# A change to a kernel

A Trainium2 kernel in raw Bass. Each change is traced through the code before it is run; then its result is given, and at the end why.

## The inputs

From the reference program:

~~~python
D_MODEL = 1024
BATCH = 1
SEQ = 2048
DEPTH = 1
DEC_BATCH = 1
DEC_SEQ = 64
PAST_LEN = 512
CHUNK = 64
GLA_HEADS = 4
GLA_DK = 64
GLA_DV = 128
GLA_GATE_RANK = 16
GLA_TAU = 16.0
GLA_W = GLA_HEADS * GLA_DV
GLA_KW = GLA_HEADS * GLA_DK
SB_HEADS = 4
SB_DH = 64
SB_W = SB_HEADS * SB_DH
SB_QBLOCK = 128
SB_KBLOCK = 128
CONV_CH = 256
CONV_W = 3
MIX_W = GLA_W + SB_W + CONV_CH
D_FF = 4 * D_MODEL
LN_EPS = 1e-5
DEEPNORM_ALPHA = (2 * DEPTH) ** 0.25
DEEPNORM_BETA = (8 * DEPTH) ** -0.25
SPLITS = (GLA_KW, GLA_KW, GLA_W, GLA_W, GLA_GATE_RANK, SB_W, SB_W, SB_W, CONV_CH, CONV_CH, CONV_CH)
N_IN = GLA_KW * 2 + GLA_W * 2 + GLA_GATE_RANK + SB_W * 3 + CONV_CH * 3
kernel_name = "hymba_gla_stickbreak_shortconv_deepnorm_step"
_drawn_inputs = setup_inputs
def setup_inputs(seed: int = 0) -> dict:
    key = jax.random.key(seed)
    ks = jax.random.split(key, 24)
    def nrm(k, shape, s=1.0):
        return jax.random.normal(k, shape, jnp.float32) * s
    return {
        "x_prompt": nrm(ks[0], (BATCH, SEQ, D_MODEL)),
        "x_sample": nrm(ks[1], (DEC_BATCH, DEC_SEQ, D_MODEL)),
        "cache_sb_k": nrm(ks[2], (DEPTH, DEC_BATCH, PAST_LEN, SB_HEADS, SB_DH)),
        "cache_sb_v": nrm(ks[3], (DEPTH, DEC_BATCH, PAST_LEN, SB_HEADS, SB_DH)),
        "state_gla": nrm(ks[4], (DEPTH, DEC_BATCH, GLA_HEADS, GLA_DK, GLA_DV), 2.0),
        "state_conv": nrm(ks[5], (DEPTH, DEC_BATCH, CONV_W - 1, CONV_CH)),
        "ln_in_g": 1.0 + nrm(ks[6], (D_MODEL,), 0.02),
        "ln_in_b": nrm(ks[7], (D_MODEL,), 0.02),
        "w_in": nrm(ks[8], (DEPTH, D_MODEL, N_IN), D_MODEL ** -0.5),
        "w_gate_up": nrm(ks[9], (DEPTH, GLA_GATE_RANK, GLA_KW), GLA_GATE_RANK ** -0.5),
        "b_gate": nrm(ks[10], (DEPTH, GLA_KW), 0.02),
        "gla_norm_g": 1.0 + nrm(ks[11], (DEPTH, GLA_W), 0.02),
        "conv_w": nrm(ks[12], (DEPTH, CONV_W, CONV_CH), CONV_W ** -0.5),
        "w_out": nrm(ks[13], (DEPTH, MIX_W, D_MODEL), MIX_W ** -0.5 * DEEPNORM_BETA),
        "ln1_g": 1.0 + nrm(ks[14], (DEPTH, D_MODEL), 0.02),
        "ln1_b": nrm(ks[15], (DEPTH, D_MODEL), 0.02),
        "w_up": nrm(ks[16], (DEPTH, D_MODEL, D_FF), D_MODEL ** -0.5),
        "w_down": nrm(ks[17], (DEPTH, D_FF, D_MODEL), D_FF ** -0.5 * DEEPNORM_BETA),
        "ln2_g": 1.0 + nrm(ks[18], (DEPTH, D_MODEL), 0.02),
        "ln2_b": nrm(ks[19], (DEPTH, D_MODEL), 0.02),
    }
def setup_inputs(seed=0):
    import zlib
    import numpy as np
    out = dict(_drawn_inputs(seed))
    spreads = {}
    factors = {'cache_sb_k': 18.695,
     'b_gate': 6.314,
     'gla_norm_g': 23.69,
     'ln1_g': 2.75,
     'ln1_b': 2.758,
     'ln2_g': 8.42,
     'ln2_b': 8.247,
     'cache_sb_v': 3.32,
     'state_conv': 3.028}
    for name, (base, spread) in spreads.items():
        noise = np.random.default_rng([zlib.crc32(name.encode()), seed]).standard_normal(out[name].shape)
        drawn = base * np.exp(spread * noise) if base else spread * noise
        out[name] = __import__('jax').numpy.asarray(drawn.astype(out[name].dtype))
    for name, factor in factors.items():
        out[name] = (out[name] * factor).astype(out[name].dtype)
    return out
~~~

## The kernel

This version passes the check below. Parts that the changes do not touch are left out, as marked.

~~~python
from contextlib import ExitStack
import numpy as np
import concourse.bass as bass
import concourse.mybir as mybir
F32 = mybir.dt.float32
F32R = mybir.dt.float32r
I32 = mybir.dt.int32
ALU = mybir.AluOpType
ACT = mybir.ActivationFunctionType
P = 128
D = 1024
KT = D // P
SEQ, DEC, PAST = 2048, 64, 512
# ... lines 14 to 16 left out
CHUNK = 64
# ... lines 18 to 46 left out
    def sb(self, name, shape, dt=F32):
        return self.stack.enter_context(self.nc.sbuf_tensor(f"{self.tag}_{name}", shape, dt))
# ... lines 49 to 62 left out
def load_row_broadcast(eng, dst, row, sem):
    eng.dma_start(dst, row.rearrange("(o d) -> o d", o=1).to_broadcast([P, D])).then_inc(sem, 16)
# ... lines 65 to 70 left out
def split_product(pe, out, lhs_hi, lhs_lo, rhs_hi, rhs_lo, first, last, skip=False):
    pe.matmul(out, lhs_hi, rhs_hi, start=first, stop=False, skip_group_check=skip)
    pe.matmul(out, lhs_lo, rhs_hi, start=False, stop=False, skip_group_check=skip)
    return pe.matmul(out, lhs_hi, rhs_lo, start=False, stop=last, skip_group_check=skip)
def phase_in(nc, a, x_tile, xn_dram, zt_dram, gv_dram, mixt_dram, ks_dram, vs_dram, wd_dram, k_p, v_p, k_s, v_s, lasting):
    WW = 528
    WSTAGE, OUTS, BANKS = 4, 6, 6
# ... lines 78 to 83 left out
    with s:
# ... lines 85 to 102 left out
        S = s.sem
# ... lines 104 to 200 left out
        for st in order[began:]:
# ... lines 202 to 212 left out
        for st in order:
# ... lines 214 to 346 left out
                        act.dma_start(zt_dram[u["row"]:u["row"] + u["mw"], t:t + n], slot[:u["mw"], :n]).then_inc(sem, 16)
# ... lines 348 to 375 left out
        def _(dve):
            dve.memset(cu[:, :, 0:2], 0.0).then_inc(conv_step, 1)
            for what, *at in order:
# ... lines 379 to 392 left out
                elif what == "norm_b":
# ... lines 394 to 400 left out
                    dve.scalar_tensor_tensor(out=xn[:c, sl, :], in0=xs[:c, sl, :], scalar=mv[:c, sl, 0:1], in1=g_b[:c, :], op0=ALU.subtract, op1=ALU.mult).then_inc(scaled, 1)
                    dve.wait_ge(rstd_done, j + 1)
                    dve.wait_ge(scaled, j + 1)
                    dve.scalar_tensor_tensor(out=xn[:c, sl, :], in0=xn[:c, sl, :], scalar=rstd[:c, sl:sl + 1], in1=b_b[:c, :], op0=ALU.mult, op1=ALU.add).then_inc(normed, 1)
# ... lines 405 to 412 left out
                elif what == "w":
# ... lines 414 to 420 left out
                    if w == 0:
                        dve.wait_ge(small_in, 48)
                        dve.tensor_scalar(gn[:], gn[:], QSCALE, None, ALU.mult).then_inc(gn_scaled, 1)
                elif what == "unit":
# ... lines 425 to 432 left out
                    elif kind == "silu":
# ... lines 434 to 436 left out
                        dve.scalar_tensor_tensor(out=slot, in0=ps[:, :u["n"]], scalar=gn[:, h:h + 1], in1=slot, op0=ALU.mult, op1=ALU.mult).then_inc(d_out, 1)
                    elif kind == "ch":
                        x, o, n_step = u["x"], u["o"], conv_no[i] + 1
                        before = d_no[i] - len(pieces(u))
# ... lines 441 to 450 left out
                        for c, n, at_u in pieces(u):
                            dve.tensor_tensor(cu[:, x, at_u + 2:at_u + 2 + n], ps[:, c:c + n], cy[:, x, o + c:o + c + n], ALU.mult).then_inc(d_out, 1)
# ... lines 453 to 455 left out
                        for c, n, at_u in pieces(u):
# ... lines 457 to 459 left out
                            dve.tensor_scalar(y, cu[:, x, at_u + 2:at_u + 2 + n], cw[:, x, 2:3], None, ALU.mult).then_inc(conv_step, 1)
                            for w in range(2):
                                n_step += 1
                                dve.wait_ge(conv_step, n_step)
                                dve.scalar_tensor_tensor(out=y, in0=cu[:, x, at_u + w:at_u + w + n], scalar=cw[:, x, w:w + 1], in1=y,
                                                         op0=ALU.mult, op1=ALU.add).then_inc(conv_step, 1)
                            n_step += 1
                    elif kind == "cb":
# ... lines 468 to 471 left out
                        for c, cnt, _ in pieces(u):
                            dve.tensor_tensor(outb[:, slot_no[i] % OUTS, c:c + cnt], ps[:, c:c + cnt], cy[:, x, o + c:o + c + cnt], ALU.mult).then_inc(d_out, 1)
# ... lines 474 to 559 left out
        def _(pe):
            pe.wait_ge(ident_loaded, 16)
            for what, *at in order:
                if what == "turn":
# ... lines 564 to 566 left out
                    for q in range(2):
                        if prior[(("turn", j), q)]:
                            pe.wait_ge(*prior[(("turn", j), q)])
                        for k in range(4):
                            mm = pe.transpose(ps_t[:, q, k * P:k * P + c], xn[:c, j % 2, (4 * q + k) * P:(4 * q + k + 1) * P], ident[:c, :c])
                        mm.then_inc(turned, 1)
                elif what == "kturn":
# ... lines 574 to 578 left out
                    for p in range(2):
                        mm = pe.transpose(ps_t[:, q, p * P:p * P + n], outb[:n, slot_no[i] % OUTS, p * P:p * P + P], ident[:n, :n])
                    mm.then_inc(k_turned, 1)
                elif what == "unit":
# ... lines 583 to 588 left out
                    for k in range(KT):
                        if i == by_chunk[gc][0]:
                            pe.wait_ge(wlo_done, KT * gc + k + 1)
                        tok = slice(u["o"], u["o"] + u["n"])
                        hx, lx = xh[:, g % 2, k, tok], xl[:, g % 2, k, tok]
                        if "tile" in u:
                            mm = split_product(pe, ps_m[:u["n"], i % BANKS, :], hx, lx, wh[:, gc % 2, k, :512], wl[:, gc % 2, k, :512], k == 0, k == KT - 1)
                        else:
                            col = slice(u["m0"], u["m0"] + u["mw"])
                            if u["m0"] == 512:
                                pe.matmul(ps_m[:u["mw"], i % BANKS, :u["n"]], wg[:, k, :], hx, start=k == 0, stop=False)
                                mm = pe.matmul(ps_m[:u["mw"], i % BANKS, :u["n"]], wg[:, k, :], lx, start=False, stop=k == KT - 1)
                                continue
                            mm = split_product(pe, ps_m[:u["mw"], i % BANKS, :u["n"]], wh[:, gc % 2, k, col], wl[:, gc % 2, k, col], hx, lx, k == 0, k == KT - 1)
                    mm.then_inc(unit_done, 1)
def phase_gla(nc, a, zt_dram, gv_dram, mixt_dram, lasting):
    GG = [(g * 512, 512) for g in range(SEQ // 512)] + [(SEQ, DEC)]
    NG = len(GG)
    NL = len(LEVELS)
    QSCALE = DK ** -0.5
    EX, VS = 3, 3
    BY_ROWS = 2
    s = Scope(nc, "p2")
    with s:
        ident, ones = s.sb("ident", [P, P]), s.sb("ones", [P, P])
        masks = s.sb("masks", [P, NL * 64 + P])
        starts = s.sb("starts", [P, 512])
        eps = s.sb("eps", [P, 1])
        wgu = s.sb("wgu", [2 * RANK, 256])
        bg = s.sb("bg", [P, 2])
        glow = s.sb("glow", [2 * RANK, 2, 512])
        gq, gk = s.sb("gq", [P, 2, 2, 512]), s.sb("gk", [P, 2, 2, 512])
        gy, ga = s.sb("gy", [P, 2, 512]), s.sb("ga", [P, 2, 512])
        bc = s.sb("bc", [P, 2, 2, 512])
# ... lines 623 to 630 stand in the diff
        kt = s.sb("kt", [P, 2, 256])
        st = s.sb("st", [P, 3, 2, P])
        sq, rn = s.sb("sq", [P, 512]), s.sb("rn", [P, 512])
        on = s.sb("on", [P, 2, 4, P])
        ps_g = s.ps("ps_g", [P, 512])
        ps_l = s.ps("ps_l", [P, 2, 512])
        ps_k = s.ps("ps_k", [P, 512])
        ps_s = s.ps("ps_s", [P, 2, 512])
        ps_o = s.ps("ps_o", [P, 2, 512])
        S = s.sem
        gate_in, consts_in, consts_set = S("gate_in"), S("consts_in"), S("consts_set")
        group_in, gg_in = s.sems("group_in", 2), s.sems("gg_in", 2)
        v_in = s.sems("v_in", VS)
        st_in, st_out = S("st_in"), lasting.states
        gate_mm, gate_y, gate_abs, gate_exp, gate_ln, gate_l, cum_done = (S(n) for n in (
            "gate_mm", "gate_y", "gate_abs", "gate_exp", "gate_ln", "gate_l", "cum_done"))
        eb_done, qs_done = S("eb_done"), S("qs_done")
        ks_arg, ks_exp, ks_done = S("ks_arg"), S("ks_exp"), S("ks_done")
        lev_arg, lev_exp, lev_mul, lev_mm, lev_put, put_a = (S(n) for n in ("lev_arg", "lev_exp", "lev_mul", "lev_mm", "lev_put", "put_a"))
        k_turned, k_out, kv_mm, st_new = S("k_turned"), S("k_out"), S("kv_mm"), S("st_new")
        inter_done, intra_done = S("inter_done"), S("intra_done")
# ... lines 652 to 654 left out
        def level_blocks(g):
            nt = max(1, GG[g][1] // P)
            found = [(li, list(range(nt))) for li in range(NL)]
            return found + [(NL, list(range(x, min(nt, x + 2)))) for x in range(0, nt, 2)]
        tiles, chunks, group_tiles = [], [], []
        for g, (t0, n) in enumerate(GG):
            m = min(P, n)
            group_tiles.append([])
            for i in range(max(1, n // P)):
                cs = list(range(len(chunks), len(chunks) + m // CHUNK))
                chunks += [(len(tiles), x) for x in range(m // CHUNK)]
                group_tiles[g].append(len(tiles))
                tiles.append((g, i, m, cs))
# ... lines 668 to 683 left out
        for g in range(NG):
# ... lines 685 to 695 left out
            for j in group_tiles[g]:
                cs, more = tiles[j][3], j + 1 < len(tiles)
# ... lines 698 to 701 left out
                order += [("intra", j), ("inter", cs[0]), ("state", cs[0])]
                fill()
                if len(cs) > 1:
                    order += [("inter", cs[1]), ("state", cs[1])]
# ... lines 706 to 718 left out
        def before(c):
            return 2 if c == FIRST_STREAM else c % 2
# ... lines 721 to 743 left out
        def halves(x, g, hs, n):
            y = x[:, :, :n].rearrange("p a (b two h) -> p a b two h", two=2, h=hs)
            return y[:, :, :, 0, :], y[:, :, :, 1, :]
        block = s.stack.enter_context(nc.Block())
        def store_tile(sp, j):
            g, i, m, cs = tiles[j]
# ... lines 750 to 753 left out
        def _(sp):
            for x in range(2):
                sp.dma_start(wgu[RANK * x:RANK * x + RANK, :], a["w_gate_up"][0]).then_inc(gate_in, 16)
            for it in order:
                if it[0] == "load":
# ... lines 759 to 763 left out
                    if g >= 2:
                        sp.wait_ge(ks_done, g - 1)
                        sp.wait_ge(lev_mm, last_bank[(g - 2, NL)])
                        sp.wait_ge(qs_done, 2 * (g - 1))
                        sp.wait_ge(gate_mm, 2 * (g - 1))
                    sp.dma_start(glow[:, sl_, :n], zt_dram[Z_GL:Z_GL + 2 * RANK, t0:t0 + n]).then_inc(group_in[sl_], 16)
                    sp.dma_start(gq[:, sl_, :, :n], zt_dram[Z_GQ:Z_GQ + 256, t0:t0 + n].rearrange("(a p) t -> p a t", p=P)).then_inc(group_in[sl_], 16)
# ... lines 771 to 773 left out
                    t0, n = GG[g]
                    sl_ = g % 2
                    sp.dma_start(gg[:, sl_, :, :n], zt_dram[Z_GR:Z_GR + 512, t0:t0 + n].rearrange("(a p) t -> p a t", p=P)).then_inc(gg_in[sl_], 16)
                elif it[0] == "v_in":
                    j = it[1]
                    g, i, m, cs = tiles[j]
                    t = GG[g][0] + i * P
                    if j >= VS:
                        sp.wait_ge(o_mm, j - VS + 1)
                    sp.dma_start(v[:m, j % VS, :], gv_dram[t:t + m, :]).then_inc(v_in[j % VS], 16)
                elif it[0] == "norm":
                    store_tile(sp, it[1])
            sp.wait_ge(st_new, len(chunks))
            sp.dma_start(a["gla_state_p"][0, 0].rearrange("(a two) k v -> (two k) a v", two=2), st[:, FIRST_STREAM % 2, :, :]).then_inc(st_out, 16)
            sp.dma_start(a["gla_state_s"][0, 0].rearrange("(a two) k v -> (two k) a v", two=2), st[:, (FIRST_STREAM + 1) % 2, :, :]).then_inc(st_out, 16)
            sp.wait_ge(st_out, 32)
            for q in range(2):
                sp.wait_ge(on_st[q], 16 * len([j for j in range(len(tiles)) if j % 2 == q]))
        @block.scalar
        def _(act):
            act.preload_act_table_set("natural_log_exp_and_others")
            with nc.allow_non_contiguous_dma(reason="a few values by partition"):
# ... lines 796 to 802 stand in the diff
                    g = at[0]
                    n = GG[g][1]
                    if g:
                        act.wait_ge(cum_done, 2 * g)
                    for p in range(2):
                        act.wait_ge(gate_mm, 2 * g + p + 1)
                        act.activation(gy[:, p, :n], ps_g[:, :n], ACT.Identity, bias=bg[:, p:p + 1]).then_inc(gate_y, 1)
                    act.wait_ge(gate_y, 2 * g + 2)
                    if g:
                        act.wait_ge(gate_l, g)
                    act.activation(ga[:, :, :n], gy[:, :, :n], ACT.Abs).then_inc(gate_abs, 1)
                elif step == "gate_log":
                    g = at[0]
                    n = GG[g][1]
                    act.wait_ge(gate_abs, g + 1)
                    act.activation(ga[:, :, :n], ga[:, :, :n], ACT.Exp, scale=-1.0).then_inc(gate_exp, 1)
                    act.wait_ge(gate_exp, g + 1)
                    act.activation(ga[:, :, :n], ga[:, :, :n], ACT.Ln, bias=1.0).then_inc(gate_ln, 1)
                elif step == "gate_sum":
                    g = at[0]
                    n, q = GG[g][1], g % 2
                    act.wait_ge(cum_done, 2 * (g + 1))
                    if g >= 2:
                        act.wait_ge(st_new, tiles[tiles_before[g - 1]][3][0])
                    act.activation(eb[:, q, :, :n], bc[:, q, :, :n], ACT.Exp, scale=1.0 / TAU).then_inc(eb_done, 1)
                    act.wait_ge(ks_arg, g + 1)
                    act.activation(ksf[:, q, :, :n], ksf[:, q, :, :n], ACT.Exp, scale=1.0 / TAU).then_inc(ks_exp, 1)
                elif step == "level_arg" and at[1] < NL:
                    g, li = at
                    n, x = GG[g][1], lev_no[(g, li)]
                    act.wait_ge(lev_arg, 2 * (x - g + 1))
                    act.activation(ex[:, x % EX, :, :n], ex[:, x % EX, :, :n], ACT.Exp, scale=1.0 / TAU).then_inc(lev_exp, 1)
                elif step == "level_put" and at[1] < BY_ROWS:
                    g, li = at
                    n = GG[g][1]
                    b, w, nt, hs = bank_no[(g, li, 0)], min(P, n), max(1, n // P), LEVELS[li]
                    wo = w // 2
                    if g >= 2 and li == 0:
                        act.wait_ge(o_mm, tiles_before[g - 1])
                    for e in range(2):
                        act.wait_ge(lev_mm, 2 * b + e + 1)
                        dst = att[:, g % 2, e, :nt, :, :w].rearrange("p a h t -> p (a h) t")
                        for x in range(w // (2 * hs)):
                            rows = slice(2 * hs * x, 2 * hs * x + hs)
                            put = act.activation(dst[rows, :, 2 * hs * x + hs:2 * hs * x + 2 * hs],
                                                 ps_l[rows, e, :2 * nt * wo].rearrange("p (x t) -> p x t", x=2 * nt)[:, :, hs * x:hs * x + hs], ACT.Copy)
                        put.then_inc(put_a, 1)
                elif step == "turn":
                    j = at[0]
                    m = tiles[j][2]
                    act.wait_ge(k_turned, j + 1)
                    if j >= 2:
                        act.wait_ge(kv_mm, tiles[j - 2][3][-1] + 1)
                    act.activation(kt[:m, j % 2, :], ps_k[:m, 0:256], ACT.Copy).then_inc(k_out, 1)
                elif step == "squares":
                    j = at[0]
                    m = tiles[j][2]
                    act.wait_ge(o_mm, j + 1)
                    if j:
                        act.wait_ge(n_mm, j)
                    act.activation(sq[:, :4 * m], ps_o[:, j % 2, :4 * m], ACT.Square).then_inc(sq_done, 1)
                elif step == "root":
                    j = at[0]
                    m = tiles[j][2]
                    act.wait_ge(n_mm, j + 1)
                    if j:
                        act.wait_ge(o_norm, j)
                    act.activation(rn[:, :4 * m], ps_g[:, :4 * m], ACT.Ln, scale=QSCALE * QSCALE / DV, bias=eps[:, :]).then_inc(n_ln, 1)
                    act.wait_ge(n_ln, j + 1)
                    act.activation(rn[:, :4 * m], rn[:, :4 * m], ACT.Exp, scale=-0.5).then_inc(n_exp, 1)
        @block.vector
# ... lines 874 to 881 stand in the diff
                    n, q = GG[g][1], g % 2
                    dve.wait_ge(gate_ln, g + 1)
                    dve.scalar_tensor_tensor(out=gy[:, :, :n], in0=gy[:, :, :n], scalar=0.0, in1=ga[:, :, :n], op0=ALU.min, op1=ALU.subtract)\
                       .then_inc(gate_l, 1)
                    dve.wait_ge(gate_l, g + 1)
                    for p in range(2):
                        dve.tensor_tensor_scan(bc[:, q, p, :n], starts[:, :n], gy[:, p, :n], 0.0, ALU.mult, ALU.add).then_inc(cum_done, 1)
                    dve.wait_ge(cum_done, 2 * g + 2)
                    b4 = bc[:, q, :, :n].rearrange("p a (c t) -> p a c t", t=CHUNK)
                    k4 = ksf[:, q, :, :n].rearrange("p a (c t) -> p a c t", t=CHUNK)
                    if g >= 2:
                        dve.wait_ge(k_turned, tiles_before[g - 1])
                    dve.tensor_tensor(k4, b4[:, :, :, CHUNK - 1:CHUNK].to_broadcast([P, 2, n // CHUNK, CHUNK]), b4, ALU.subtract).then_inc(ks_arg, 1)
                elif step == "decay":
                    g = at[0]
                    n, q = GG[g][1], g % 2
                    dve.wait_ge(eb_done, g + 1)
# ... lines 899 to 908 stand in the diff
                    g, li = at
                    n, x, q = GG[g][1], lev_no[(g, li)], g % 2
                    hs = LEVELS[li]
                    b1, b2 = halves(bc[:, q], g, hs, n)
                    e1, e2 = halves(ex[:, x % EX], g, hs, n)
                    cut = b1[:, :, :, hs - 1:hs].to_broadcast([P, 2, n // (2 * hs), hs])
                    if x >= EX:
                        dve.wait_ge(lev_mm, last_bank[lev_by_no[x - EX]])
                    dve.tensor_tensor(e1, cut, b1, ALU.subtract).then_inc(lev_arg, 1)
                    dve.tensor_tensor(e2, b2, cut, ALU.subtract).then_inc(lev_arg, 1)
                elif step == "level_mul" and at[1] < NL:
                    g, li = at
                    n, x, q = GG[g][1], lev_no[(g, li)], g % 2
                    hs = LEVELS[li]
                    dve.wait_ge(lev_exp, x - g + 1)
                    e1, e2 = halves(ex[:, x % EX], g, hs, n)
# ... lines 925 to 936 stand in the diff
                    if g >= 2 and li == BY_ROWS:
                        dve.wait_ge(o_mm, tiles_before[g - 1])
                    for (lj, ts) in level_blocks(g):
                        if lj != li:
                            continue
                        b, w, nt = bank_no[(g, li, ts[0])], min(P, n), len(ts)
                        for e in range(2):
                            dve.wait_ge(lev_mm, 2 * b + e + 1)
                            if li == NL and e == 0:
                                dve.wait_ge(lev_put, put_no[2 * b - 1][1])
                            if li < NL:
                                dst = att[:w, g % 2, e, ts[0]:ts[0] + nt, :, :w].rearrange("p a h t -> p (a h) t")
                                hs, wo = LEVELS[li], w // 2
                                nb = w // (2 * hs)
                                for_pairs = dst.rearrange("p x (b two h) -> p x b two h", two=2, h=hs)[:, :, :, 1, :]
                                data = ps_l[:w, e, :2 * nt * wo].rearrange("p (x b h) -> p x b h", x=2 * nt, h=hs)
                                mk = masks[:w, 64 * li:64 * li + wo].bitcast(I32).rearrange("p (b h) -> p b h", h=hs).unsqueeze(1).to_broadcast([w, 2 * nt, nb, hs])
                            else:
                                for_pairs = att[:w, g % 2, :, ts[0]:ts[0] + nt, e, :w]
                                data = ps_l[:w, e, :2 * nt * w].rearrange("p (x a t) -> p x a t", x=2, a=nt)
                                mk = masks[:w, 64 * NL:64 * NL + w].bitcast(I32).unsqueeze(1).unsqueeze(1).to_broadcast([w, 2, nt, w])
                            dve.copy_predicated(for_pairs, mk, data).then_inc(lev_put, 1)
                elif step == "state":
                    c = at[0]
                    ct, x = chunks[c]
# ... lines 962 to 968 stand in the diff
                        dve.wait_ge(st_new, c)
                        pt, px = chunks[c - 1]
                        if px == len(tiles[pt][3]) - 1:
                            dve.wait_ge(o_mm, pt + 1)
                        else:
                            dve.wait_ge(inter_done, inter_no[c - 1])
                    for p in range(2):
                        ins = dve.scalar_tensor_tensor(out=st[:, (c + 1) % 2, p, :], in0=st[:, before(c), p, :], scalar=eb[:, q, p, end:end + 1],
                                                       in1=ps_s[:, c % 2, P * p:P * p + P], op0=ALU.mult, op1=ALU.add)
                    ins.then_inc(st_new, 1)
                elif step == "norm":
                    j = at[0]
                    g, i, m, cs = tiles[j]
                    q = g % 2
                    dve.wait_ge(n_exp, j + 1)
                    dve.wait_ge(gg_in[q], 16 * (g // 2 + 1))
                    if j >= 2:
                        dve.wait_ge(on_st[j % 2], 16 * (j // 2))
                    dve.tensor_tensor(on[:, j % 2, :, :m], ps_o[:, j % 2, :4 * m].rearrange("p (h t) -> p h t", h=4),
                                      rn[:, :4 * m].rearrange("p (h t) -> p h t", h=4), ALU.mult).then_inc(o_norm, 1)
                    dve.wait_ge(o_norm, j + 1)
                    dve.tensor_tensor(on[:, j % 2, :, :m], on[:, j % 2, :, :m], gg[:, q, :, i * P:i * P + m], ALU.mult).then_inc(o_gate, 1)
        @block.tensor
        def _(pe):
            pe.wait_ge(gate_in, 48)
            gates_seen = tiles_seen = 0
            for step, *at in order:
                if step == "gate":
                    g = at[0]
                    n = GG[g][1]
                    pe.wait_ge(group_in[g % 2], 48 * (g // 2 + 1))
                    for p in range(2):
                        if gates_seen:
                            pe.wait_ge(gate_y, gates_seen)
                        if tiles_seen:
                            pe.wait_ge(n_ln, tiles_seen)
                        pe.matmul(ps_g[:, :n], wgu[:, P * p:P * p + P], glow[:, g % 2, :n], start=True, stop=True).then_inc(gate_mm, 1)
                        gates_seen += 1
                elif step == "level_product":
                    g, li = at
# ... lines 1009 to 1015 stand in the diff
                        b = bank_no[(g, li, ts[0])]
                        for e in range(2):
                            if b:
                                pe.wait_ge(*put_no[2 * b - 2 + e])
                            for n, t in enumerate(ts):
# ... lines 1021 to 1028 stand in the diff
                                    at_ = (pr * len(ts) + n) * w
                                    mm = pe.matmul(ps_l[:w, e, at_:at_ + w], gk[r, g % 2, pr, cols], gq[r, g % 2, pr, cols],
                                                   start=n + pr == 0, stop=n + pr == len(ts), skip_group_check=True)
                            mm.then_inc(lev_mm, 1)
                elif step == "turn":
                    j = at[0]
                    g, i, m, cs = tiles[j]
                    pe.wait_ge(consts_in, 64)
                    pe.wait_ge(ks_done, g + 1)
                    if j:
                        pe.wait_ge(k_out, j)
                    for p in range(2):
                        mm = pe.transpose(ps_k[:m, P * p:P * p + P], ksf[:, g % 2, p, i * P:i * P + m], ident[:, :])
                    mm.then_inc(k_turned, 1)
                elif step == "kv":
                    j = at[0]
                    g, i, m, cs = tiles[j]
                    pe.wait_ge(v_in[j % VS], 16 * (j // VS + 1))
                    pe.wait_ge(k_out, j + 1)
                    for x, c in enumerate(cs):
                        r = slice(64 * x, 64 * x + 64)
                        if c >= 2:
                            pe.wait_ge(st_new, c - 1)
                        for p in range(2):
                            for e in range(2):
                                h = 2 * p + e
                                mm = pe.matmul(ps_s[64 * e:64 * e + 64, c % 2, P * p:P * p + P], kt[r, j % 2, 64 * h:64 * h + 64],
                                               v[r, j % VS, P * h:P * h + P], start=True, stop=True, skip_group_check=True)
                        mm.then_inc(kv_mm, 1)
                elif step == "intra":
                    j = at[0]
                    g, i, m, cs = tiles[j]
                    pe.wait_ge(v_in[j % VS], 16 * (j // VS + 1))
                    pe.wait_ge(lev_put, put_by_group[g][0])
                    pe.wait_ge(put_a, put_by_group[g][1])
                    if j >= 2:
                        pe.wait_ge(o_norm, j - 1)
                    for h in range(HEADS):
                        mm = pe.matmul(ps_o[:, j % 2, h * m:h * m + m], v[:m, j % VS, P * h:P * h + P], att[:m, g % 2, h // 2, i, h % 2, :m],
                                       start=h == 0, stop=False, skip_group_check=True)
                    if m == 64:
                        mm.then_inc(intra_done, 1)
                        pe.wait_ge(intra_done, 1)
                elif step == "inter":
                    c = at[0]
# ... lines 1074 to 1090 stand in the diff
                    m = tiles[j][2]
                    pe.wait_ge(sq_done, j + 1)
                    pe.wait_ge(gate_y, gates_seen)
                    if j:
                        pe.wait_ge(n_ln, j)
                    pe.matmul(ps_g[:, :4 * m], ones[:, :], sq[:, :4 * m], start=True, stop=True).then_inc(n_mm, 1)
# ... lines 1097 to 1104 stand in the diff
    SIG, KEEP, AW = 2, 3, 3
    SCALE = SBD ** -0.5
    KEYS = SEQ + PAST + DEC
    NG = len(GROUPS)
    s = Scope(nc, "p3")
    with s:
        ident = s.sb("ident", [P, P])
        g_b, b_b = s.sb("g_b", [P, D]), s.sb("b_b", [P, D])
        xh = s.sb("xh", [P, KT, NMAX], F32R)
        xl = s.sb("xl", [P, KT, NMAX], F32R)
        res = s.sb("res", [P, 9, D])
        sh = s.sb("sh", [P, len(BLOCKS), 2, 256], F32R)
        sl = s.sb("sl", [P, len(BLOCKS), 2, 256], F32R)
        y, ytmp = s.sb("y", [P, NF, NMAX]), s.sb("ytmp", [P, 2, 256])
        rest = s.sb("rest", [P, 2, NF, DEC], F32R)
        wp = s.sb("wp", [P, WRING, 2, 1024], F32R)
        stats, mv = s.sb("stats", [P, 12]), s.sb("mv", [P, 2])
        veps, rstd, power = s.sb("veps", [P, 1]), s.sb("rstd", [P, 1]), s.sb("power", [P, 1])
        identb, causalb = s.sb("identb", [P, P], BF16), s.sb("causalb", [P, P], BF16)
        qraw = s.sb("qraw", [P, 2, 256])
        qh, ql = s.sb("qh", [P, 2, 256], F32R), s.sb("ql", [P, 2, 256], F32R)
        kk = s.sb("kk", [P, 2, 512], F32R)
# ... lines 1127 to 1134 left out
        ps_z, ps_a, ps_o = s.ps("ps_z", [P, 512]), s.ps("ps_a", [P, 512]), s.ps("ps_o", [P, 512])
        kst = sh[:].rearrange("p a b c -> p (a b c)")[:, 0:2048].rearrange("p (h n) -> p h n", h=SBH)
        vst = sl[:].rearrange("p a b c -> p (a b c)")[:, 0:2048].rearrange("p (t h d) -> p t h d", t=4, h=SBH)
        S = s.sem
# ... lines 1139 to 1185 left out
        due, at = [], 0.0
# ... lines 1187 to 1233 left out
        def out_steps(g):
            steps = [("mix", g, k) for k in (0, 1, 2, 3, 6, 7)]
            for kh in range(2):
                if kh:
                    at_ = len(steps) - len(gtiles[g])
                    steps[at_:at_] = [("mix_load", g, 4), ("mix_load", g, 5)]
# ... lines 1240 to 1313 left out
        for i, st in enumerate(dense):
# ... lines 1315 to 1360 left out
        for i, st in enumerate(dense):
# ... lines 1362 to 1386 left out
        for st in order:
# ... lines 1388 to 1452 left out
        def source_of(block):
            half, cols = {"a11": (0, 0), "s2": (0, 0), "a21": (0, 256), "s1": (0, 256), "a12": (2, 0), "s4": (2, 0), "a22": (2, 256)}.get(block, (None, None))
            return ytmp[:, :, :] if block == "s3" else y[:, half:half + 2, cols:cols + 256]
# ... lines 1456 to 1500 left out
        def _(sp):
# ... lines 1502 to 1504 left out
            for what, *at in order:
                if what == "w_load":
# ... lines 1507 to 1511 left out
                    dst = stage(n)
                    if kind == "up":
                        c0 = (w[0] * NF + w[1]) * P
                        sp.dma_start(dst.rearrange("p (k f) -> p k f", k=KT),
                                     a["w_up"][0].rearrange("(k p) f -> p k f", p=P)[:, :, c0:c0 + P]).then_inc(w_loaded[n % WSTG], 16)
                    else:
                        x, h, q = w
                        r0 = 4 * x + 2 * q
                        sp.dma_start(dst.rearrange("p (f n) -> p f n", f=2),
# ... lines 1521 to 1593 left out
                elif what == "v_load":
                    u = at[0]
                    un = units[u]
                    nt, m = (1, DEC) if un["chunk"] == 5 else (max(un["widths"]) // P, P)
                    if u >= 2:
                        sp.wait_ge(av_done, units[u - 2]["item1"])
                    sp.dma_start(vv[:m, u % 2, :nt, :].bitcast(F32),
                                 vs_dram[heads[un["head"]]["h"], :m, 4 * un["chunk"]:4 * un["chunk"] + nt, :]).then_inc(v_in[u % 2], 16)
# ... lines 1602 to 1610 left out
        def _(act):
# ... lines 1612 to 1614 left out
            for what, *at in order:
# ... lines 1616 to 1681 left out
                    m, w = units[u]["tiles"][i][1], units[u]["widths"][i]
# ... lines 1683 to 1696 left out
                elif what == "o_out":
# ... lines 1698 to 1702 left out
                    act.activation(otmp[:, j % 2, :n], ps_o[64:128, :n], ACT.Copy).then_inc(o_half, 1)
        @block.vector
        def _(dve):
# ... lines 1706 to 1710 left out
            def add_product(d, bank, g, h, ti, scale):
# ... lines 1712 to 1717 left out
                dve.scalar_tensor_tensor(out=acc, in0=acc, scalar=scale, in1=ps_d[:c, bank, :], op0=ALU.mult, op1=ALU.add).then_inc(d_free, 1)
            def layer_norm(step, g, ti):
# ... lines 1720 to 1732 left out
                dve.scalar_tensor_tensor(out=acc, in0=acc, scalar=mv[:c, 0:1], in1=g_b[:c, :], op0=ALU.subtract, op1=ALU.mult).then_inc(scaled, 1)
                dve.wait_ge(rstd_done, n + 1)
                dve.wait_ge(scaled, n + 1)
                dve.scalar_tensor_tensor(out=acc, in0=acc, scalar=rstd[:c, :], in1=b_b[:c, :], op0=ALU.mult, op1=ALU.add).then_inc(ln_done, 1)
            for what, *at in order:
# ... lines 1738 to 1832 left out
                elif what == "scan":
                    n = at[0]
                    u, i, before = slots[n]
                    m, w = units[u]["tiles"][i][1], units[u]["widths"][i]
# ... lines 1837 to 1841 left out
                    if before is not None:
                        bu, bi, _ = slots[before]
                        dve.wait_ge(scan_done, before + 1)
                        at0 = 512 - units[bu]["widths"][bi]
                        start = keep[:m, before % KEEP, at0:at0 + 1]
                    dve.tensor_tensor_scan(keep[:m, n % KEEP, 512 - w:513][:, ::-1], tg[:m, n % SIG, 512 - w:513][:, ::-1],
                                           zero[:m, :].to_broadcast([m, w + 1]), start, ALU.mult, ALU.add).then_inc(scan_done, 1)
                elif what == "mul" and at[0] % 2 == 0:
                    n = at[0]
                    u, i, _ = slots[n]
                    m, w = units[u]["tiles"][i][1], units[u]["widths"][i]
# ... lines 1853 to 1856 left out
                    dve.tensor_tensor(aw[:m, u % AW, i, :w], sg[:m, n % SIG, :w], keep[:m, n % KEEP, 513 - w:513], ALU.mult).then_inc(a_dve, 1)
# ... lines 1858 to 1862 left out
                elif what == "o_out":
# ... lines 1864 to 1868 left out
                    dve.tensor_tensor(ob[:, j % 2, :n], ps_o[0:64, :n], otmp[:, j % 2, :n], ALU.add).then_inc(o_free, 1)
        @block.gpsimd
        def _(pool):
            pool.memset(power[:], -0.5).then_inc(power_set, 1)
            pool.wait_ge(power_set, 1)
            for what, *at in order:
# ... lines 1875 to 1881 left out
                if what == "mul" and at[0] % 2:
                    n = at[0]
                    u, i, _ = slots[n]
                    m, w = units[u]["tiles"][i][1], units[u]["widths"][i]
# ... lines 1886 to 1889 left out
                    pool.tensor_tensor(aw[:m, u % AW, i, :w], sg[:m, n % SIG, :w], keep[:m, n % KEEP, 513 - w:513], ALU.mult).then_inc(a_pool, 1)
        @block.tensor
        def _(pe):
            pe.wait_ge(consts_in, 32)
            pe.wait_ge(consts_done, 2)
            for what, *at in order:
                if what == "out":
# ... lines 1897 to 1902 left out
                    for f in range(4):
                        if f % 2 == 0:
                            wait_halves(pe, u + f // 2)
                        k, cols = 4 * kh + f, slice(512 * (f % 2), 512 * (f % 2) + 512)
                        mm = split_product(pe, ps_d[:c, b, :], xh[:, k, o:o + c], xl[:, k, o:o + c],
                                           wp[:, (u + f // 2) % WRING, 0, cols], wp[:, (u + f // 2) % WRING, 1, cols], f == 0, f == 3)
                    mm.then_inc(d_mm, 1)
                elif what == "down":
# ... lines 1911 to 1915 left out
                    for f in range(NF):
                        if f % 2 == 0:
                            wait_halves(pe, u + f // 2)
                        cols = slice(512 * (f % 2), 512 * (f % 2) + 512)
# ... lines 1920 to 1926 left out
                        mm = split_product(pe, ps_d[:cc, b, :], high, low, wp[:, (u + f // 2) % WRING, 0, cols], wp[:, (u + f // 2) % WRING, 1, cols],
                                           f == 0, f == NF - 1)
                    mm.then_inc(d_mm, 1)
                elif what == "product":
# ... lines 1931 to 1935 left out
                    def rest_tile():
                        pe.wait_ge(rest_lo, c + 1)
                        for i in range(2):
                            f = i if n == 0 else 2 + i
                            mm = split_product(pe, ps_d[:DEC, 4, :], rest[:, 0, f, :], rest[:, 1, f, :], wp[:, u % WRING, 0, 512 * i:512 * i + 512],
                                               wp[:, u % WRING, 1, 512 * i:512 * i + 512], i == 0 and n != 1, i == 1 and n == 1, skip=True)
                        return mm
# ... lines 1943 to 1946 left out
                    for x in range(2):
# ... lines 1948 to 1950 left out
                        for i in range(2):
                            high, low = (t[:, place_of(block), i, P * x:P * x + P] for t in (sh, sl))
                            mm = split_product(pe, ps_d[:, b, :], high, low, wp[:, u % WRING, 0, 512 * i:512 * i + 512], wp[:, u % WRING, 1, 512 * i:512 * i + 512],
                                               i == 0 and n in (0, 1, 3), i == 1, skip=True)
                        mm.then_inc(d_mm, 1)
                    if (st, 2) in bank_of and n == 1:
                        rest_tile().then_inc(d_mm, 1)
                elif what == "rest":
                    g, c, u = at
                    wait_halves(pe, u)
                    for i in range(2):
                        mm = split_product(pe, ps_d[:DEC, 4, :], rest[:, 0, i, :], rest[:, 1, i, :], wp[:, u % WRING, 0, 512 * i:512 * i + 512],
                                           wp[:, u % WRING, 1, 512 * i:512 * i + 512], False, i == 1, skip=True)
                    mm.then_inc(d_mm, 1)
                elif what == "xturn":
# ... lines 1966 to 1968 left out
                    for q in range(2):
# ... lines 1970 to 1972 left out
                        for k in range(4):
                            mm = pe.transpose(ps_d[:, b, k * P:k * P + c], res[:c, res_at(g, ti), (4 * q + k) * P:(4 * q + k + 1) * P], ident[:c, :c])
                        mm.then_inc(d_mm, 1)
                elif what == "up":
# ... lines 1977 to 1979 left out
                    for x, (o, cc) in enumerate(moving(GROUPS[g][1])):
# ... lines 1981 to 1983 left out
                        for k in range(KT):
                            cols = slice(P * k, P * k + P)
                            mm = split_product(pe, ps_d[:, b, :cc], wp[:, u % WRING, 0, cols], wp[:, u % WRING, 1, cols],
                                               xh[:, k, o:o + cc], xl[:, k, o:o + cc], k == 0, k == KT - 1)
                        mm.then_inc(up_mm, 1)
                elif what == "pk":
# ... lines 1990 to 1994 left out
                    for t in range(4):
                        mm = pe.transpose(ps_a[:, t * P:t * P + P], raw_k[:, t, P * p:P * p + P], ident[:, :])
                    mm.then_inc(a_mm, 1)
                elif what == "z":
# ... lines 1999 to 2001 left out
                    (o, m), w, qs = un["tiles"][i], un["widths"][i], un["head"] % 2
# ... lines 2003 to 2006 left out
                    if un["diag"]:
                        pe.matmul(ps_z[:m, w - m:w], identb[:m, :m], causalb[:m, :m], start=True, stop=False, skip_group_check=True)
                    pe.matmul(ps_z[:m, :w], qh[:, qs, o:o + m], kk[:, u % 2, :w], start=not un["diag"], stop=False, skip_group_check=True)
                    pe.matmul(ps_z[:m, :w], ql[:, qs, o:o + m], kk[:, u % 2, :w], start=False, stop=True, skip_group_check=True).then_inc(z_done, 1)
                elif what == "turn":
# ... lines 2012 to 2017 left out
                    for k0, kn, i0, off, nq in turned_columns(k)[0]:
                        for i in range(i0, len(units[u]["tiles"])):
                            o, m = units[u]["tiles"][i]
                            c0 = off + o - P * i0
                            mm = pe.transpose(ps_a[:kn, c0:c0 + m], aw[:m, u % AW, i, k0:k0 + kn], ident[:m, :m])
                    mm.then_inc(a_mm, 1)
                elif what == "weigh":
# ... lines 2025 to 2032 left out
                    for x, (k0, kn, i0, off, nq) in enumerate(turned_columns(k)[0]):
                        out, vs = ps_o[:, P * i0:P * i0 + nq], vv[:kn, u % 2, y + x, :]
                        pe.matmul(out, vs, ath[:kn, k % 2, off:off + nq], start=opens and x == 0, stop=False, skip_group_check=True)
                        mm = pe.matmul(out, vs, atl[:kn, k % 2, off:off + nq], start=False, stop=k + 1 == heads[j]["item1"], skip_group_check=True)
                    mm.then_inc(av_done, 1)
# ... lines 2038 to 2076 left out
def shape_constants():
# ... lines 2078 to 2080 left out
    for hs in LEVELS:
        second = np.array([t for t in range(P) if (t // hs) % 2 == 1])[None, :]
        level_masks.append(((s_ // (2 * hs) == second // (2 * hs)) & ((s_ // hs) % 2 == 0)).astype(np.float32))
    level_masks.append((s_ == t_).astype(np.float32))
    chunk_start = np.ones((P, T), np.float32)
    chunk_start[:, ::CHUNK] = 0.0
# ... lines 2087 to 2094 left out
LEVELS = (32, 16, 8, 4, 2, 1)
# ... lines 2096 to 2109 left out
~~~

## The check

Each version is built for the chip and then run in the instruction-level simulator with its race detector on. The run must end, and the outputs must be finite and agree with the reference within bounds. A version can fail by a data race, a semaphore race, a deadlock, NaN or inf, wrong values, a read of memory that it has not written, or a refusal by the build. The simulator fills memory that was never written with NaN and refuses most reads of bytes that still belong to an earlier tile.

## Change 1, to the kernel above

~~~diff
--- before.py
+++ after.py
@@ -623,8 +623,8 @@
         ex = s.sb("ex", [P, EX, 2, 512])
         att = s.sb("att", [P, 2, 2, 4, 2, P])
         eb = s.sb("eb", [P, 2, 2, 512])
-        qb = s.sb("qb", [P, EX, 2, 2, 256])
-        qs = s.sb("qs", [P, 2, 2, 2, 512])
+        qb = s.sb("qb", [P, EX, 2, 256])
+        qs = s.sb("qs", [P, 2, 2, 512])
         ksf = s.sb("ksf", [P, 2, 2, 512])
         gg = s.sb("gg", [P, 2, 4, 512])
         v = s.sb("v", [P, VS, 512])
@@ -796,7 +796,7 @@
                 act.dma_start(bg[:], a["b_gate"][0].rearrange("(a p) -> p a", p=P)).then_inc(gate_in, 16)
             for dst, src in ((starts[:], a["chunk_start"][:, :512]), (masks[:], a["level_masks"]), (ident[:], a["ident"]), (ones[:], a["ones"])):
                 act.dma_start(dst, src).then_inc(consts_in, 16)
-            act.wait_ge(consts_set, 5)
+            act.wait_ge(consts_set, 3)
             act.wait_ge(gate_in, 48)
             for step, *at in order:
                 if step == "gate":
@@ -874,8 +874,8 @@
         def _(dve):
             dve.memset(eps[:], LN_EPS).then_inc(consts_set, 1)
             dve.memset(st[:, 0, :, :], 0.0).then_inc(consts_set, 1)
-            dve.memset(att[:], 0.0).then_inc(consts_set, 1)
             dve.wait_ge(consts_in, 64)
+            dve.wait_ge(consts_set, 3)
             for step, *at in order:
                 if step == "gate_sum":
                     g = at[0]
@@ -899,10 +899,7 @@
                     if g >= 2:
                         dve.wait_ge(o_mm, tiles_before[g - 1])
                     dve.wait_ge(group_in[q], 48 * (g // 2 + 1))
-                    dve.wait_ge(consts_set, 5)
-                    for e in range(2):
-                        r = slice(64 * e, 64 * e + 64)
-                        dve.tensor_tensor(qs[r, q, :, e, :n], eb[r, q, :, :n], gq[r, q, :, :n], ALU.mult).then_inc(qs_done, 1)
+                    dve.tensor_tensor(qs[:, q, :, :n], eb[:, q, :, :n], gq[:, q, :, :n], ALU.mult).then_inc(qs_done, 1)
                     dve.wait_ge(ks_exp, g + 1)
                     dve.tensor_tensor(ksf[:, q, :, :n], ksf[:, q, :, :n], gk[:, q, :, :n], ALU.mult).then_inc(ks_done, 1)
                 elif step == "level_arg" and at[1] < NL:
@@ -925,12 +922,9 @@
                     k1, _ = halves(gk[:, q], g, hs, n)
                     _, q2 = halves(gq[:, q], g, hs, n)
                     dve.tensor_tensor(e1, e1, k1, ALU.mult).then_inc(lev_mul, 1)
-                    dve.wait_ge(consts_set, 5)
                     if x >= EX:
                         dve.wait_ge(lev_mm, last_bank[lev_by_no[x - EX]])
-                    for e in range(2):
-                        r = slice(64 * e, 64 * e + 64)
-                        dve.tensor_tensor(qb[r, x % EX, :, e, :n // 2].rearrange("p a (b h) -> p a b h", h=hs), e2[r], q2[r], ALU.mult).then_inc(lev_mul, 1)
+                    dve.tensor_tensor(qb[:, x % EX, :, :n // 2].rearrange("p a (b h) -> p a b h", h=hs), e2, q2, ALU.mult).then_inc(lev_mul, 1)
                 elif step == "level_put" and at[1] >= BY_ROWS:
                     g, li = at
                     n = GG[g][1]
@@ -962,7 +956,7 @@
                     g, i, m, cs = tiles[ct]
                     q, end = g % 2, i * P + x * CHUNK + CHUNK - 1
                     dve.wait_ge(kv_mm, c + 1)
-                    dve.wait_ge(consts_set, 5)
+                    dve.wait_ge(consts_set, 3)
                     if c == FIRST_STREAM:
                         dve.wait_ge(st_in, 16)
                     if c:
@@ -1009,7 +1003,7 @@
                     x = lev_no[(g, li)]
                     w = min(P, GG[g][1])
                     if li < NL:
-                        pe.wait_ge(lev_mul, 3 * (x - g + 1))
+                        pe.wait_ge(lev_mul, 2 * (x - g + 1))
                     for (lj, ts) in level_blocks(g):
                         if lj != li:
                             continue
@@ -1021,8 +1015,10 @@
                                 cols = slice(t * P, t * P + w)
                                 if li < NL:
                                     wo = w // 2
-                                    mm = pe.matmul(ps_l[:w, e, n * w:n * w + w], ex[:, x % EX, e, cols], qb[:, x % EX, e, :, t * wo:t * wo + wo],
-                                                   start=n == 0, stop=n == len(ts) - 1, skip_group_check=True)
+                                    for y in range(2):
+                                        r = slice(64 * y, 64 * y + 64)
+                                        mm = pe.matmul(ps_l[:w, e, n * w + y * wo:n * w + y * wo + wo], ex[r, x % EX, e, cols], qb[r, x % EX, e, t * wo:t * wo + wo],
+                                                       start=n + y == 0, stop=n == len(ts) - 1 and y == 1, skip_group_check=True)
                                     continue
                                 r = slice(64 * e, 64 * e + 64)
                                 for pr in range(2):
@@ -1074,17 +1070,19 @@
                     j, x = chunks[c]
                     g, i, m, cs = tiles[j]
                     q = g % 2
-                    pe.wait_ge(qs_done, 2 * (g + 1))
+                    pe.wait_ge(qs_done, g + 1)
                     if c == FIRST_STREAM:
                         pe.wait_ge(st_in, 16)
                     elif c:
                         pe.wait_ge(st_new, c)
                     else:
-                        pe.wait_ge(consts_set, 5)
+                        pe.wait_ge(consts_set, 3)
                     cols = slice(i * P + x * CHUNK, i * P + x * CHUNK + CHUNK)
                     for pr in range(2):
-                        mm = pe.matmul(ps_o[:, j % 2, 2 * m * pr:2 * m * pr + 2 * m].rearrange("p (e t) -> p e t", e=2)[:, :, x * CHUNK:x * CHUNK + CHUNK],
-                                       st[:, before(c), pr, :], qs[:, q, pr, :, cols], start=False, stop=x == len(cs) - 1 and pr == 1, skip_group_check=True)
+                        for e in range(2):
+                            r, to = slice(64 * e, 64 * e + 64), 2 * m * pr + m * e + x * CHUNK
+                            mm = pe.matmul(ps_o[:, j % 2, to:to + CHUNK], st[r, before(c), pr, :], qs[r, q, pr, cols],
+                                           start=False, stop=x == len(cs) - 1 and pr == e == 1, skip_group_check=True)
                     mm.then_inc(o_mm if x == len(cs) - 1 else inter_done, 1)
                 elif step == "squares":
                     j = at[0]
@@ -1097,8 +1095,7 @@
                     tiles_seen = j + 1
         @block.gpsimd
         def _(pool):
-            pool.memset(qs[:], 0.0).then_inc(consts_set, 1)
-            pool.memset(qb[:], 0.0).then_inc(consts_set, 1)
+            pool.memset(att[:], 0.0).then_inc(consts_set, 1)
 def phase_tail(nc, a, zt_dram, mixt_dram, xn_dram, ks_dram, vs_dram, wd_dram, wp_dram, y_tile, lasting):
     BF16 = mybir.dt.bfloat16
     WRING, WSTG, DB = 4, 2, 5
~~~

### Trace

1. The diff, in order:
 - `qb` loses one axis of 2 and becomes `[P, EX, 2, 256]`. `qs` becomes `[P, 2, 2, 512]`.
 - ACT waits `consts_set` 3 instead of 5.
 - DVE drops the `att` memset and adds a wait for `consts_set` 3 at its start.
 - In "decay", two half-partition multiplies into `qs` become one, with one `qs_done`.
 - In "level_mul", two half multiplies into `qb` become one.
 - In "state", the `consts_set` wait becomes 3.
 - In "level_product", the `lev_mul` wait becomes 2 per level, and one K=128 matmul into bank `e` of `ps_l` becomes two K=64 matmuls on rows 0-63 and 64-127.
 - In "inter", the `qs_done` wait becomes `g + 1`, and one K=128 matmul per pair becomes two K=64 ones into bank `j % 2` of `ps_o`.
 - Pool memsets only `att`.

2. Space and legality. Both buffers shrink. `att` is in SBUF, so a Pool memset is allowed. The new matmul operands start at partitions 0 or 64 on both sides.

3. `consts_set`: the increments are eps, st and att, three in all. Every changed wait asks for 3, which is the full count, so no subset can satisfy it. ACT writes `att` in "level_put" only after its wait for 3, and DVE likewise. PE reads of `att` come after `lev_put` and `put_a`. Is any zero in `qs` or `qb` still needed? Group 0 writes `qs[:, 0, :, :512]` over all partitions before the product reads it, and the 64-row slices take the place of the zeros. This closes.

4. Addresses in "level_product". The old output at `n * w` took the moving free dims (head, wo), so head y sat at `n * w + y * wo`. The new formula gives the same place: w=128 and wo=64 put n=0,y=1 at 64 and n=3,y=1 at 448. The masks and `data` views match. The start flag is set only at n=0,y=0. It clears the bits of the bank for the quadrants written, and later disjoint columns overwrite. The values are right if the writes are orderly.

5. Addresses in "inter". With m=128, pr=1, e=1 and x=1, `to` = 256+128+64 = 448, as the old view had it. Accumulation onto "intra" has `start=False`. The last stop is at pr=e=1. This is equivalent.

6. `lev_mul`: there are now two increments per level, and the wait is `2 * (x - g + 1)`. Level number x includes one slot per group for NL, which the `- g` removes. For g=0, x=0 it waits for 2, the e1 and qb products of that level. This closes.

7. `qs_done`: there is now one increment per group and five groups (NG = 2048/512 + 1 = 5). The PE wait `g + 1` agrees. Does another reader keep the old count? The SP load prints `sp.wait_ge(qs_done, 2 * (g - 1))` under `if g >= 2`, and no hunk touches it.
 - At g=2 it asks for 2, which means groups 0 and 1, stricter than before but reachable in count.
 - At g=3 it asks for 4. Groups 0, 1 and 2 give 3. The fourth comes from the decay of group 3, behind `dve.wait_ge(group_in[q], 48 * (g // 2 + 1))` = 96 on slot 1, and the third load for that slot's second round is the very load SP is holding.
 - Even the gate of group 3 on PE needs that `group_in`.
 SP stops for ever at g=3, and g=4 would ask for 6 of at most 5. This is a certain hang, provided the run gets that far.

8. Row tiles. The new level product issues, back to back with no wait, a matmul with stationary rows 0-63 (y=0) and one with rows 64-127 (y=1), both into `ps_l[:w, e, ...]`. Each `ps_l[:, e]` is 512 fp32, which is one 2 KiB bank. Is the order of PE issue enough? The Trainium skill's page on PSUM says that different row tiles may not access one bank at the same time and that software must synchronise them. It reports that two such TensorE writes into one bank and quadrant raise the collision error even at disjoint columns. The TensorE page says row-tiled matmuls run concurrently, starting about 4 ns apart. For w=128 both matmuls write all four quadrants of bank e, so n=0 with y=0 and y=1 collide, and so does every later pair.

9. Do the older places face the same situation? The li == NL product uses rows `64 * e` into bank `e`, so each bank has one row tile. "kv" uses rows `64 * x` into bank `c % 2`, and x equals `c % 2` for the full tiles. For m=64, "intra" (64 rows) and the following 128-row "inter" share a bank, and there the code has `mm.then_inc(intra_done, 1)` with `pe.wait_ge(intra_done, 1)`. That wait orders PE against itself in a case where the row count changes within one bank. The passing kernel therefore keeps row tiles of one bank apart everywhere, and the new pairs do not.

10. "inter" repeats it: for pr=0, e=0 uses rows 0-63 and e=1 uses rows 64-127, both into `ps_o[:, j % 2]`, with no wait between.

11. Order of the two faults. The colliding pairs first occur in group 0, level 0, whose inputs are the first load (g=0, no `qs_done` wait). The hang needs the load of g=3. The unordered bank writes occur on every schedule because nothing in the PE stream separates them, and they come well before SP's stall blocks the run. A checker that reports only after the run would see the hang instead. The forecast is a PSUM bank conflict between the two row halves in "level_product", with the stale `2 * (g - 1)` wait as the second fault behind it.

Verdict before the run: it fails with a data race (chance of passing: 3 in 100).

### Result

The version failed with a data race.

~~~text
PsumBankConflict: PSUM bank conflict (core 0): PE WRITE(p2_ps_l) and the earlier PE WRITE(p2_ps_l) both use PSUM bank 1, partitions 0-31, and nothing orders them: the earlier instruction is PE instruction #2989 and engine PE is only synchronized with PE instructions through #2988. PSUM collision: two Tensor Engine matmuls from different row tiles (stationary operands at SBUF partitions 0 and 64, tiling mode 64x128) write the same PSUM bank quadrant (partitions 0-127 and 0-127) without ordering. The PE array runs different row tiles of one tiling mode concurrently; on trn2 this is NRT error 1004 (PSUM_COLLISION) at 4 or more fp32 columns per matmul and silently wrong sums at 1-2 columns.
Prior Instruction I-8554 :  PE Matmult wait:S[p2_lev_mul]>=2 out=[dt.float32@p2_ps_l_set:[[1024, 128], [1, 64]]] in=[dt.float32@p2_qb_set:[[1536, 64], [1, 64]], dt.float32@p2_ex_set:[[3072, 64], [1, 128]]] start_tensor_calc=True stop_tensor_calc=False tile_size=(64, 128) tile_position=(0, 0) 
Current Instruction I-8555 :  PE Matmult out=[dt.float32@p2_ps_l_set+64:[[1024, 128], [1, 64]]] in=[dt.float32@p2_qb_set+98304:[[1536, 64], [1, 64]], dt.float32@p2_ex_set+196608:[[3072, 64], [1, 128]]] start_tensor_calc=False stop_tensor_calc=False tile_size=(64, 128) tile_position=(64, 0) 
~~~

## Trying a fix

Step 8 found this fault: I-8554 and I-8555, rows 0-63 and 64-127 at `p2_ps_l_set` and `+64`, write PSUM bank 1 without order. Steps 10 and 7 found the same slip in "inter" and the stale `2 * (g - 1)`. PE must wait at every change of row tile, and SP must count one `qs_done` per group.

~~~diff
--- before.py
+++ after.py
@@ -765,5 +765,5 @@
                         sp.wait_ge(ks_done, g - 1)
                         sp.wait_ge(lev_mm, last_bank[(g - 2, NL)])
-                        sp.wait_ge(qs_done, 2 * (g - 1))
+                        sp.wait_ge(qs_done, g - 1)
                         sp.wait_ge(gate_mm, 2 * (g - 1))
                     sp.dma_start(glow[:, sl_, :n], zt_dram[Z_GL:Z_GL + 2 * RANK, t0:t0 + n]).then_inc(group_in[sl_], 16)
@@ -986,5 +986,5 @@
         def _(pe):
             pe.wait_ge(gate_in, 48)
-            gates_seen = tiles_seen = 0
+            gates_seen = tiles_seen = parts = 0
             for step, *at in order:
                 if step == "gate":
@@ -1012,12 +1012,16 @@
                             if b:
                                 pe.wait_ge(*put_no[2 * b - 2 + e])
-                            for n, t in enumerate(ts):
+                            for y, n, t in [(y, n, t) for y in range(2 if li < NL else 1) for n, t in enumerate(ts)]:
                                 cols = slice(t * P, t * P + w)
                                 if li < NL:
                                     wo = w // 2
-                                    for y in range(2):
-                                        r = slice(64 * y, 64 * y + 64)
-                                        mm = pe.matmul(ps_l[:w, e, n * w + y * wo:n * w + y * wo + wo], ex[r, x % EX, e, cols], qb[r, x % EX, e, t * wo:t * wo + wo],
-                                                       start=n + y == 0, stop=n == len(ts) - 1 and y == 1, skip_group_check=True)
+                                    if y == 1 and n == 0:
+                                        pe.wait_ge(intra_done, parts)
+                                    r = slice(64 * y, 64 * y + 64)
+                                    mm = pe.matmul(ps_l[:w, e, n * w + y * wo:n * w + y * wo + wo], ex[r, x % EX, e, cols], qb[r, x % EX, e, t * wo:t * wo + wo],
+                                                   start=n + y == 0, stop=n == len(ts) - 1 and y == 1, skip_group_check=True)
+                                    if y == 0 and n == len(ts) - 1:
+                                        mm.then_inc(intra_done, 1)
+                                        parts += 1
                                     continue
                                 r = slice(64 * e, 64 * e + 64)
@@ -1063,7 +1067,6 @@
                         mm = pe.matmul(ps_o[:, j % 2, h * m:h * m + m], v[:m, j % VS, P * h:P * h + P], att[:m, g % 2, h // 2, i, h % 2, :m],
                                        start=h == 0, stop=False, skip_group_check=True)
-                    if m == 64:
-                        mm.then_inc(intra_done, 1)
-                        pe.wait_ge(intra_done, 1)
+                    mm.then_inc(intra_done, 1)
+                    parts += 1
                 elif step == "inter":
                     c = at[0]
@@ -1079,9 +1082,15 @@
                         pe.wait_ge(consts_set, 3)
                     cols = slice(i * P + x * CHUNK, i * P + x * CHUNK + CHUNK)
-                    for pr in range(2):
-                        for e in range(2):
+                    if x:
+                        pe.wait_ge(inter_done, inter_no[c - 1])
+                    for e in range(2):
+                        pe.wait_ge(intra_done, parts)
+                        for pr in range(2):
                             r, to = slice(64 * e, 64 * e + 64), 2 * m * pr + m * e + x * CHUNK
                             mm = pe.matmul(ps_o[:, j % 2, to:to + CHUNK], st[r, before(c), pr, :], qs[r, q, pr, cols],
                                            start=False, stop=x == len(cs) - 1 and pr == e == 1, skip_group_check=True)
+                        if e == 0:
+                            mm.then_inc(intra_done, 1)
+                            parts += 1
                     mm.then_inc(o_mm if x == len(cs) - 1 else inter_done, 1)
                 elif step == "squares":
~~~

Each half of a bank now finishes before the other row half starts, and the second chunk also waits for the first. `intra_done` is raised and awaited by PE alone, so `parts`, at most 110, is always reachable. The start flag still comes first in its bank. The SP count is mended too. The remaining risk is a fault in left-out lines or the index `inter_no[c - 1]`, which DVE uses in the same sense; a pass is likely. Chance of passing: 86 in 100.

The patched version passed the check.

The run confirms that the values and order hold and that the run ends; the patched version was not run on a chip. The patch cures the fault: every change of row half within a bank now has a wait. "PE must wait at every change of row tile" is too strong, since the rule binds only writes to one bank and quadrant. In "level_product", one bank per row half, as in the NL product's `r = slice(64 * e, 64 * e + 64)`, could serve too if the reads of `ps_l` followed the new layout. The full-height wait after "intra" was not tested alone. The meaning of `inter_no[c - 1]` was inferred from DVE's use.

## Why change 1 failed

The rule is on the Trainium skill's PSUM page: software must order matmuls of different row tiles of one tiling mode that write one bank and quadrant, as queue order does not. A chip gives error 1004 here. One K=128 matmul over zero-padded operands protected these lines before.

The second fault's rule: a wait may count no more increments than can come before it. `qs_done` had risen twice a group.

The trace in hindsight. The forecast was right. Step 8 decided it, and step 11 placed the pair in group 0, level 0, as the message's `lev_mul` >= 2 confirms.

Step 7 has a slip: "the third load for that slot's second round" is what SP holds. The printed `glow` and `gq` loads both stand behind the wait, so at least two are held. Its arithmetic holds: 4 needed at g=3, 3 available. That hang was not run by itself. The patched version asks for `g - 1`, and its run ended.

Step 6 guesses at the unprinted `lev_no`; the patched version keeps its wait and passed. Step 9's "everywhere" reaches over left-out lines. Step 10's unordered pairs were never reached; the patched version runs them only with waits. Step 8 credits the PSUM page with "even at disjoint columns" for two TensorE writes; the page says that of two different engines, and for row tiles it is the message's +64 offset that shows it.

To carry over. When a full-height matmul is split into partition halves, check that matmuls of different row tiles of one tiling mode never write one PSUM bank and quadrant without a wait or an explicit drain between them, even at disjoint columns. When the split also changes how often a semaphore rises, recount every wait on it, on other engines too.
